# A change to a kernel

A Trainium2 kernel in Tile for eight cores. Each change is traced through the code before it is run; then its result is given, and at the end why.

## The inputs

From the reference program:

~~~python
D_MODEL = 1024
BATCH = 1
SEQ = 2048
DEPTH = 1
CHUNK = 64
CONV_A_GROUPS = 8
CONV_A_GROUP_DIM = D_MODEL // 16
CONV_A_DIM = CONV_A_GROUPS * CONV_A_GROUP_DIM
CONV_A_WIDTH = 3
DN_HEADS = 4
DN_HEAD_DIM = D_MODEL // 8
DN_DIM = DN_HEADS * DN_HEAD_DIM
DN_CONV_WIDTH = 4
MIX_DIM = CONV_A_DIM + DN_DIM
IN_PROJ_DIM = 3 * CONV_A_DIM + 4 * DN_DIM + 2 * DN_HEADS
N_GROUPS = 4
EXPERTS_PER_GROUP = 8
N_EXPERTS = N_GROUPS * EXPERTS_PER_GROUP
TOP_K = 2
EXPERT_FF = D_MODEL // 2
MOE_BLOCK = 128
EPS = 1e-6
kernel_name = "hybrid_conv_deltanet_hmoe_block"
_drawn_inputs = setup_float32
def setup_float32(seed: int = 0) -> dict:
    key = jax.random.key(0)
    ks = jax.random.split(key, 18)
    f32 = jnp.float32
    def normal(k, shape, scale):
        return jax.random.normal(k, shape, f32) * scale
    def gain(k, shape):
        return 1.0 + 0.05 * jax.random.normal(k, shape, f32)
    dt = jnp.exp(jax.random.uniform(ks[7], (DEPTH, DN_HEADS), f32, math.log(1e-3), math.log(1e-1)))
    return {
        "x": normal(ks[0], (BATCH, SEQ, D_MODEL), 1.0),
        "mix_norm_g": gain(ks[1], (DEPTH, D_MODEL)),
        "w_in": normal(ks[2], (DEPTH, D_MODEL, IN_PROJ_DIM), D_MODEL ** -0.5),
        "conv_a_w": normal(ks[3], (DEPTH, CONV_A_WIDTH, CONV_A_DIM), CONV_A_WIDTH ** -0.5),
        "conv_a_norm_g": gain(ks[4], (DEPTH, CONV_A_DIM)),
        "dn_conv_w": normal(ks[5], (DEPTH, DN_CONV_WIDTH, 3 * DN_DIM), DN_CONV_WIDTH ** -0.5),
        "dn_a_log": jnp.log(jax.random.uniform(ks[6], (DEPTH, DN_HEADS), f32, 1.0, 16.0)),
        "dn_dt_bias": dt + jnp.log(-jnp.expm1(-dt)),
        "dn_norm_g": gain(ks[8], (DEPTH, DN_HEAD_DIM)),
        "w_out": normal(ks[9], (DEPTH, MIX_DIM, D_MODEL), MIX_DIM ** -0.5),
        "ffn_norm_g": gain(ks[10], (DEPTH, D_MODEL)),
        "router_group_w": normal(ks[11], (DEPTH, D_MODEL, N_GROUPS), D_MODEL ** -0.5),
        "router_expert_w": normal(ks[12], (DEPTH, D_MODEL, N_EXPERTS), D_MODEL ** -0.5),
        "w_gate": normal(ks[13], (DEPTH, N_EXPERTS, D_MODEL, EXPERT_FF), D_MODEL ** -0.5),
        "w_up": normal(ks[14], (DEPTH, N_EXPERTS, D_MODEL, EXPERT_FF), D_MODEL ** -0.5),
        "w_down": normal(ks[15], (DEPTH, N_EXPERTS, EXPERT_FF, D_MODEL), EXPERT_FF ** -0.5),
        "final_norm_g": gain(ks[16], (D_MODEL,)),
    }
def setup_float32(seed=0):
    import zlib
    import numpy as np
    out = dict(_drawn_inputs(seed))
    spreads = {}
    factors = {}
    for name, (base, spread) in spreads.items():
        noise = np.random.default_rng([zlib.crc32(name.encode()), seed]).standard_normal(out[name].shape)
        drawn = base * np.exp(spread * noise) if base else spread * noise
        out[name] = __import__('jax').numpy.asarray(drawn.astype(out[name].dtype))
    for name, factor in factors.items():
        out[name] = (out[name] * factor).astype(out[name].dtype)
    return out
def setup_inputs():
    return {k: jnp.asarray(v).astype(jnp.bfloat16) for k, v in setup_float32(0).items()}
~~~

## The kernel

This version passes the check below. Parts that the changes do not touch are left out, as marked.

~~~python
import ml_dtypes
import numpy as np
import concourse.bass as bass
from concourse import mybir
from concourse.libnrt import ArmIdentity
from concourse.replica_groups import get_dma_mask_from_physical
from concourse.kernels.custom_comms.mesh import tile_mesh_allgather_device, tile_mesh_einops_device
F32 = mybir.dt.float32
BF = mybir.dt.bfloat16
I32 = mybir.dt.int32
U32 = mybir.dt.uint32
AF = mybir.ActivationFunctionType
OP = mybir.AluOpType
# ... lines 14 to 28 left out
def _consts():
# ... lines 30 to 36 left out
    for l in range(7):
# ... lines 38 to 40 left out
        lev.append(m + ident)
# ... lines 42 to 52 left out
def kernel(tc, ins, outs):
    nc = tc.nc
    out = outs[0]
    V, S, T, G = nc.vector, nc.scalar, nc.tensor, nc.gpsimd
# ... lines 57 to 78 left out
    ):
        def ps(shape, dt=F32):
            return psp.tile(shape, dt, name="bank", tag="bank")
# ... lines 82 to 84 left out
        G.dma_start(out=identt[:], in_=d_identb[:, :])
        identb = identt[:, 0:128]
# ... lines 87 to 97 left out
        nc.sync.dma_start(out=core[:], in_=d_core[bass.ds(pid, 1), :].to_broadcast([128, 2]))
        vecB = keep.tile([17, 128], BF, name="vecB")
        G.dma_start(out=vecB[0:12, :], in_=ins["conv_a_w"][0].rearrange("j (n p) -> (j n) p", p=128))
        G.dma_start(out=vecB[12:16, :], in_=row128(ins["conv_a_norm_g"][0]))
        G.dma_start(out=vecB[16:17, :], in_=ins["dn_norm_g"][0:1, :])
# ... lines 103 to 108 left out
        sel = keep.tile([128, sel_np.shape[1]], F32, name="sel")
        ident = sel[:, 0:128]
        ucum = sel[:, 128:256]
        selb = keep.tile([128, selb_np.shape[1]], BF, name="selb")
        ustrb = selb[:, 128:256]
        blkb = selb[:, 1152:1280]
# ... lines 115 to 117 left out
        small = keep.tile([128, small_np.shape[1]], F32, name="small")
# ... lines 119 to 123 left out
        wmoe = {}
        def silu2(out, e, src):
            S.activation(e, src, AF.Tanh, scale=0.5)
            V.scalar_tensor_tensor(out, e, 1.0, src, OP.add, OP.mult)
        def behind(i, after, reason):
            if after is not None:
                tc.add_manual_dep(i.ins, after.ins.name, mybir.DependencyInfo(mybir.DependencyClass.Sync, mybir.DependencyReason.DATA), reason=reason)
        def load_moe(names, into=None, eng=nc.sync, after=None, **kw):
            for j, nm in enumerate(names):
                kind, m = nm[:2], int(nm[2])
                src = {"wg": "w_gate", "wu": "w_up", "wd": "w_down"}[kind]
                kt = 4 if kind == "wd" else 8
                if into is None:
                    wmoe[nm] = keep.tile([128, kt, 4096 // kt], BF, name=nm, **kw)[:]
                else:
                    wmoe[nm] = into[:, j * 4096:j * 4096 + 4096].rearrange("p (k f) -> p k f", k=kt)
                i = eng.dma_start(out=wmoe[nm], in_=ins[src][0, m].rearrange("(k p) f -> p k f", p=128))
                behind(i, after, "rows of the first wave go first")
        with tc.sbuf_pool(name="p1", bufs=1) as p1, tc.sbuf_pool(name="wk", bufs=2) as wk, tc.manual_schedule(engines={nc.scalar.engine, nc.tensor.engine, nc.sync.engine}):
# ... lines 143 to 147 left out
            G.dma_start(out=adt[:, 0, :], in_=ins["dn_a_log"][0:1, :].to_broadcast([128, 4]))
            G.dma_start(out=adt[:, 1, :], in_=ins["dn_dt_bias"][0:1, :].to_broadcast([128, 4]))
            G.dma_start(out=sel[:], in_=d_sel[:, :])
            G.dma_start(out=selb[:], in_=d_selb[:, :])
            zt = p1.tile([128, 1024], BF, name="zt")
            G.memset(zt[:], 0.0)
# ... lines 154 to 160 left out
            for i in range(9):
                T.matmul(warm[:], lhsT=onesb[:], rhs=onesb[:].unsqueeze(1).to_broadcast([128, 4, 128]), start=True, stop=True)
# ... lines 163 to 165 left out
            junk = wk.tile([128, 1024], BF, name="junk", tag="rs")
            vT_ps = ps([128, 56], BF)
            T.transpose(vT_ps[:], vecA[:], identb[0:56, 0:56])
            vT = keep.tile([128, 56], F32, name="vT")
            V.tensor_copy(vT[:], vT_ps[:])
            for i in range(6):
                T.matmul(warm2[:], lhsT=onesb[:], rhs=onesb[:].unsqueeze(1).to_broadcast([128, 4, 128]), start=True, stop=True)
# ... lines 173 to 176 left out
            def mk_diag(n, eng):
                for j in range(4):
                    eng.tensor_scalar(diag(j, n), identb, vT[:, 8 + j * 12 + n:9 + j * 12 + n], None, OP.mult)
            for n in (4, 5, 6, 7, 0, 1):
                mk_diag(n, G)
# ... lines 182 to 187 left out
            for k in range(8):
                T.transpose(tph[:, k, 0:3], xh[:, k * 128:(k + 1) * 128], identb[0:3, 0:3])
            S.activation(junk[:], xs[:, 0, :], AF.Square, accum_out=st[:, 0:1])
            jh = wk.tile([128, 1024], BF, name="jh", tag="oo")
# ... lines 192 to 195 left out
            T.matmul(hsum[:, 0:3], lhsT=st[0:96, 2:3].to_broadcast([96, 128]), rhs=hmask[:], start=True, stop=True)
            for t in range(2):
                S.activation(st[:, t:t + 1], st[:, t:t + 1], AF.Ln, scale=1.0 / 1024, bias=eps_t[:, 0:1])
                S.activation(st[:, t:t + 1], st[:, t:t + 1], AF.Exp, scale=-0.5)
            S.activation(rh[:, 0:3], hsum[:, 0:3], AF.Ln, scale=1.0 / 1024, bias=eps_t[:, 0:1])
            S.activation(rh[:, 0:3], rh[:, 0:3], AF.Exp, scale=-0.5)
            for t in range(2):
                V.tensor_scalar(hn[:, t, :], xs[:, t, :], st[:, t:t + 1], None, OP.mult)
            for t in range(2):
                tpa, tpb = ps([128, 5, 128], BF), ps([128, 3, 128], BF)
                for k in range(8):
                    T.transpose(tpa[:, k, :] if k < 5 else tpb[:, k - 5, :], hn[:, t, k * 128:(k + 1) * 128], identb)
                for i in range(3 * t):
                    T.matmul(warm2[:], lhsT=onesb[:], rhs=onesb[:].unsqueeze(1).to_broadcast([128, 4, 128]), start=True, stop=True)
                V.tensor_tensor(hT[:, 0:5, 3 + t * 128:131 + t * 128], tpa[:],
                                vT[:, 0:5].unsqueeze(2).to_broadcast([128, 5, 128]), OP.mult)
                for k in range(5, 8):
                    S.activation(hT[:, k, 3 + t * 128:131 + t * 128], tpb[:, k - 5, :], AF.Copy, scale=vT[:, k:k + 1])
            hx = p1.tile([128, 8, 4], F32, name="hx")
            V.tensor_tensor(hx[:, :, 0:3], tph[:, :, 0:3], vT[:, 0:8].unsqueeze(2).to_broadcast([128, 8, 3]), OP.mult)
            V.scalar_tensor_tensor(hT[:, :, 0:3], hx[:, :, 0:3], core[:, 0:1], rh[:, 0:3].unsqueeze(1).to_broadcast([128, 8, 3]), OP.mult, OP.mult)
            def proj(g, m):
                pp = ps([128, 260])
                for k in range(8):
                    T.matmul(pp[:, 0:259], lhsT=wt[g][:, k, m * 128:(m + 1) * 128], rhs=hT[:, k, 0:259], start=(k == 0), stop=(k == 7))
                return pp
# ... lines 222 to 226 left out
            def conv_cp(n):
                pp = pjs[n]
                pjs[n] = wk.tile([128, 260], BF, name="pj", bufs=4)
                S.copy(pjs[n][:, 0:259], pp[:, 0:259])
# ... lines 231 to 233 left out
            def conv_b(n):
# ... lines 235 to 237 left out
                th = wk.tile([128, 260], F32, name="th", tag="th")[:, 0:256]
                silu2(qkv[:, n, :], th, cp[:])
                if n < 8:
                    sqs[n] = wk.tile([128, 256], BF, name="sq", bufs=4)
# ... lines 242 to 259 left out
            V.tensor_tensor(col3(tmp), ba[:, :, 4:8], adt[:, 1:2, :].to_broadcast([128, 2, 4]), OP.add)
# ... lines 261 to 265 left out
            V.scalar_tensor_tensor(col(tmp2), col(tmp), 0.0, col(tmp2), OP.max, OP.add)
            V.scalar_tensor_tensor(col3(gg), col3(tmp2), -1.0, ea[:].unsqueeze(1).to_broadcast([128, 2, 4]), OP.mult, OP.mult)
            conv_a(4)
            S.activation(col(beta), col(beta), AF.Tanh, scale=0.5)
            V.tensor_scalar(col(beta), col(beta), 0.5, 0.5, OP.mult, OP.add)
# ... lines 271 to 293 left out
            def zero_part(w):
                nc.sync.dma_start(out=part[w][0:1024, :].rearrange("(t p) d -> p t d", p=128), in_=zt[:].unsqueeze(1).to_broadcast([128, 8, 1024]))
# ... lines 296 to 308 left out
            V.scalar_tensor_tensor(col(R1c), col(lnk), 0.5, col(Gc), OP.mult, OP.add)
            R1s = split3(R1c)
            V.scalar_tensor_tensor(col(tmp2), col(lnk), -0.5, col(Gc), OP.mult, OP.add)
# ... lines 312 to 317 left out
            G.tensor_copy(DT, identb.unsqueeze(1).to_broadcast([128, 8, 128]))
            G.tensor_copy(D, identb.unsqueeze(1).to_broadcast([128, 8, 128]))
            vbk = sub(pxa, 0, 256)
            kd = keep.tile([128, 8, 128], BF, name="kd", tag="t8", bufs=1)
            def bc(c, t):
                return sm[:, c, t * 4:t * 4 + 4].unsqueeze(2).to_broadcast([128, 4, 128])
# ... lines 324 to 327 left out
            S.activation(col(tmp), col(lnk), AF.Exp, scale=-0.5)
# ... lines 329 to 331 left out
            for t in range(2):
# ... lines 333 to 336 left out
                kks.append(kk)
            for t in range(2):
                r1 = ps([128, 4, 128])
                for h in range(4):
                    u = t * 4 + h
                    T.matmul(r1[:, h, :], lhsT=identb, rhs=m_str, start=True, stop=False)
                    for j in range(3):
                        T.matmul(r1[:, h, :], lhsT=R1s[:, j, u:u + 1].to_broadcast([128, 128]), rhs=identb, start=False, stop=(j == 2))
                r1s.append(r1)
            conv_p(10)
            conv_p(11)
            for t in range(2):
                e1 = ee[:, t]
                for h in range(4):
                    u = t * 4 + h
                    S.activation(e1[:, h, :], r1s[t][:, h, :], AF.Exp, bias=sm[:, Gc, u:u + 1], scale=-1.0)
# ... lines 353 to 360 left out
            def prep_kt(t):
                us = slice(t * 4, t * 4 + 4)
                kps = ps([128, 4, 128], BF)
                for h in range(4):
                    T.transpose(kps[:, h, :], qkv[:, 4 + h, t * 128:(t + 1) * 128], identb)
                V.tensor_tensor(vbk[:, us, 128:256], kps[:], bc(skb, t), OP.mult)
                V.tensor_tensor(kd[:, us, :], kps[:], bc(skd, t), OP.mult)
            def prep_v(t):
                us = slice(t * 4, t * 4 + 4)
                kps = ps([128, 4, 128], BF)
                for h in range(4):
                    T.transpose(kps[:, h, :], qkv[:, 8 + h, t * 128:(t + 1) * 128], identb)
                V.tensor_tensor(vbk[:, us, 0:128], kps[:], bc(hb, t), OP.mult)
            r2s = {}
            def prep_r_p(t):
                r2s[t] = ps([128, 4, 128])
                for h in range(4):
                    u = t * 4 + h
                    for j in range(3):
                        T.matmul(r2s[t][:, h, :], lhsT=R2s[0][:, j, u:u + 1].to_broadcast([128, 128]), rhs=identb, start=(j == 0), stop=(j == 2))
            def prep_r(t):
# ... lines 382 to 386 left out
                e2, e3 = ee[:, t], wk.tile([128, 4, 128], F32, name="e3", tag="oo")[:]
# ... lines 388 to 394 left out
                G.tensor_tensor(qd[:, us, :], qkv[:, 0:4, tsl], e3, OP.mult)
# ... lines 396 to 403 left out
            def z_tile(m, pp=None):
                pp = pp or proj(6, m)
                th = wk.tile([128, 260], F32, name="th", tag="th")[:, 0:256]
                silu2(z2[:, m, :], th, pp[:, 3:259])
# ... lines 408 to 417 left out
            for l in range(7):
                s = 1 << l
                if l:
                    Q = sub(pxb, 1024 + l % 3 * 1024, 128)
                    G.tensor_copy(Q, identb.unsqueeze(1).to_broadcast([128, 8, 128]))
                else:
                    Q = DT
                mask = halves(selb[:, 256 + l * 128:384 + l * 128].unsqueeze(1).to_broadcast([128, 4, 128]), s, True)
                iod = halves(identb.unsqueeze(1), s, True)[:, 0]
                for t in range(2):
                    us = slice(t * 4, t * 4 + 4)
                    pq = ps([128, 4, 64 // s, s])
                    for h in range(4):
                        u = t * 4 + h
                        T.matmul(pq[:, h], lhsT=Ln_[:, u, :], rhs=halves(DT[:, u:u + 1, :], s, True)[:, 0] if l else iod, start=True, stop=l > 0)
                        if not l:
                            T.matmul(pq[:, h], lhsT=identb, rhs=iod, start=False, stop=True)
                    V.tensor_tensor(halves(Q[:, us, :], s, True), pq[:], mask, OP.mult)
                if l == 0:
                    for t in range(2):
                        us = slice(t * 4, t * 4 + 4)
                        V.tensor_tensor(Ln_[:, us, :], Ln_[:, us, :], identb.unsqueeze(1).to_broadcast([128, 4, 128]), OP.add)
                filler()
                for t in range(2):
                    us = slice(t * 4, t * 4 + 4)
                    if l:
                        p2 = ps([128, 4, 64 // s, s])
                        for h in range(4):
                            u = t * 4 + h
                            T.matmul(p2[:, h], lhsT=D[:, u, :], rhs=halves(Q[:, u:u + 1, :], s, True)[:, 0], start=True, stop=True)
                        S.copy(halves(DT[:, us, :], s, True), p2[:])
                    if l < 6:
# ... lines 450 to 453 left out
                        (S.copy if l else V.tensor_copy)(halves(D[:, us, :], s, False), p3[:])
# ... lines 455 to 459 left out
            for u2 in (0, 2, 1, 3):
                pu = ps([128, 2, 256])
                for i in range(2):
                    u = u2 * 2 + i
                    T.matmul(pu[:, i, :], lhsT=DT[:, u, :], rhs=vbk[:, u, :], start=True, stop=True)
                S.copy(uw[:, u2 * 2:u2 * 2 + 2, :], pu[:])
# ... lines 466 to 468 left out
            for h2 in range(2):
# ... lines 470 to 480 left out
                S.copy(N0[:, h2 * 2:h2 * 2 + 2, :], pn[:])
            mn = p1.tile([128, 4, 256], BF, name="mn", tag="yT")
            for h in range(4):
# ... lines 484 to 487 left out
                (S.copy if h % 2 == 0 else V.tensor_copy)(mn[:, h, :], pm[:])
# ... lines 489 to 493 left out
            def s_step(r):
                psd = ps([128, 2, 128])
                psa = ps([128, 2, 128])
                for h in range(2, 4):
                    T.matmul(psa[:, h - 2, :], lhsT=identb, rhs=mnv[:, r, h, 128:256], start=True, stop=False)
# ... lines 499 to 501 left out
                S.copy(Sall[:, r + 1, 256:512].rearrange("p (h f) -> p h f", h=2), psa[:])
                V.tensor_tensor(Sall[:, r + 1, 0:256].rearrange("p (h f) -> p h f", h=2), psd[:], mnv[:, r, 0:2, 128:256], OP.add)
            load_w(1)
            nc.sync.dma_start(out=w_out[:], in_=ins["w_out"][0].rearrange("(k p) n -> p k n", p=128))
            G.dma_start(out=small[:], in_=d_small[:, :])
            G.dma_start(out=wr_b[:, :, 0:4], in_=ins["router_group_w"][0].rearrange("(k p) n -> p k n", p=128))
            G.dma_start(out=wr_b[:, :, 4:36], in_=ins["router_expert_w"][0].rearrange("(k p) n -> p k n", p=128))
            G.dma_start(out=gf8[:], in_=row128(ins["ffn_norm_g"][0]))
            G.dma_start(out=gfb[:], in_=ins["ffn_norm_g"][0:1, :].to_broadcast([128, 1024]))
            G.dma_start(out=gfin[:], in_=ins["final_norm_g"][:].unsqueeze(0).to_broadcast([128, 1024]))
# ... lines 512 to 514 left out
            T.transpose(vB_ps[:], vecB[:], identb[0:17, 0:17])
            vB = keep.tile([128, 17], F32, name="vB")
            V.tensor_copy(vB[:], vB_ps[:])
            yc = [p1.tile([128, 4, 128], F32, name=f"yc{t}") for t in range(2)]
            phs = {}
            def a_hc_p(m2, t, g):
                pp = ps([128, 2, 131])
                for i in range(2):
                    m = m2 * 2 + i
                    for k in range(8):
                        T.matmul(pp[:, i, :], lhsT=wt[g][:, k, m * 128:(m + 1) * 128], rhs=hT[:, k, t * 128:t * 128 + 131], start=(k == 0), stop=(k == 7))
                phs[m2, t, g] = pp
            def a_hc_v(m2, t):
                ac = wk.tile([128, 2, 131], F32, name="ac", tag="th")
                S.copy(ac[:], phs[m2, t, 2][:])
                ch = wk.tile([128, 2, 131], F32, name="ch", tag="th")
                pin(t, V.tensor_tensor(ch[:], phs[m2, t, 0][:], ac[:], OP.mult))
                for i in range(2):
                    m = m2 * 2 + i
                    if t:
                        S.activation(yc[t][:, m, :], ch[:, i, 1:129], AF.Copy, scale=vB[:, m:m + 1])
                    else:
                        V.tensor_scalar(yc[t][:, m, :], ch[:, i, 1:129], vB[:, m:m + 1], None, OP.mult)
                    for j in range(1, 3):
                        V.scalar_tensor_tensor(yc[t][:, m, :], ch[:, i, 1 + j:129 + j], vB[:, 4 * j + m:4 * j + m + 1], yc[t][:, m, :], OP.mult, OP.add)
            def a_hc(m2, t):
                a_hc_p(m2, t, 0)
                a_hc_p(m2, t, 2)
                a_hc_v(m2, t)
            def pin(t, ins):
                if t:
                    tc.keep_in_program_order(ins)
            pbs = {}
            def a_b_p(t):
                pbs[t] = ps([128, 4, 128])
                for m in range(4):
                    for k in range(8):
                        T.matmul(pbs[t][:, m, :], lhsT=wt[1][:, k, m * 128:(m + 1) * 128], rhs=hT[:, k, 3 + t * 128:131 + t * 128], start=(k == 0), stop=(k == 7))
            def a_b_v(t):
                V.tensor_tensor(yc[t][:], yc[t][:], pbs[t][:], OP.mult)
            def a_b(t):
                a_b_p(t)
                a_b_v(t)
            def rstd_bc(src, n, lhs):
                sq = wk.tile([128, 4, 128], BF, name="sqn")
                S.activation(sq[:], src, AF.Square)
                pv = ps([128, 4, 128])
                T.matmul(pv[:], lhsT=lhs, rhs=sq[:], start=True, stop=True)
                def rest():
                    rs = wk.tile([128, 4, 128], F32, name="rs", tag="rs")
                    S.activation(rs[:], pv[:], AF.Ln, scale=1.0 / n, bias=eps_t[:, 0:1])
# ... lines 566 to 573 stand in the diff
            def lnq_cols():
                S.activation(col3(lnq), ssp[0][:], AF.Ln, bias=eps_t[:, 1:2])
                V.scalar_tensor_tensor(col(R2c), col(lnq), -0.5, col(Gc), OP.mult, OP.add)
                V.tensor_scalar(col(R2c), col(R2c), float(np.log(128.0 ** -0.5)), None, OP.add)
                return split3(R2c)
            BT = p1.tile([128, 2, 4, 128], BF, name="BT")
            Sin = p1.tile([128, 4, 128], BF, name="Sin")
            b1 = p1.tile([128, 4, 128], BF, name="b1", tag="M1T")
            hg = p1.tile([128, 1], F32, name="hg")
            V.tensor_scalar(hg[:], vB[:, 16:17], 0.5, None, OP.mult)
            def map_q(t):
                pb = ps([128, 4, 128])
                for h in range(4):
                    T.matmul(pb[:, h, :], lhsT=uw[:, t * 4 + h, 128:256], rhs=AT[:, t * 4 + h, :], start=True, stop=True)
                V.tensor_tensor(b1[:] if t else BT[:, 0], qd[:, t * 4:t * 4 + 4, :], pb[:], OP.subtract)
            def map_q2():
                pc = ps([128, 4, 128])
                for h in range(4):
                    T.matmul(pc[:, h, :], lhsT=M0[:, h, :], rhs=b1[:, h, :], start=True, stop=True)
                S.copy(BT[:, 1], pc[:])
            pos = {}
            def heads(t):
                pos[t] = ps([128, 4, 128])
                for h in range(4):
                    T.matmul(pos[t][:, h, :], lhsT=uw[:, t * 4 + h, 0:128], rhs=AT[:, t * 4 + h, :], start=True, stop=False)
                    if t:
                        T.matmul(pos[t][:, h, :], lhsT=N0[:, h, :], rhs=b1[:, h, :], start=False, stop=False)
                    T.matmul(pos[t][:, h, :], lhsT=Sin[:, h, :], rhs=BT[:, t, h, :], start=False, stop=True)
            def heads_out(t, rs):
                oo = wk.tile([128, 4, 128], F32, name="oo", tag="oo")
                V.scalar_tensor_tensor(oo[:], pos[t][:], hg[:, 0:1], rs[:], OP.mult, OP.mult)
                V.tensor_tensor(yT[:, 4:8, t * 128:t * 128 + 128], oo[:], z2[:, :, t * 128:t * 128 + 128], OP.mult)
            x2 = keep.tile([128, 2, 1024], F32, name="x2", tag="x2")
            xo = {}
            def out_proj(t, nh, ks):
# ... lines 609 to 613 left out
                if not fresh:
                    V.tensor_tensor(x2[:, t, nh * 512:(nh + 1) * 512], xo[t, nh][:], xs[:, t, nh * 512:(nh + 1) * 512], OP.add)
# ... lines 616 to 620 left out
            def route_w():
                gps2 = ps([128, 128], BF)
                T.transpose(gps2[:, 0:8], gf8[:], identb[0:8, 0:8])
                V.tensor_copy(gfT[:], gps2[:, 0:8])
                V.tensor_tensor(wr[:], wr_b[:], gfT[:].unsqueeze(2).to_broadcast([128, 8, 36]), OP.mult)
                V.memset(lg[:], -BIG)
            def route(t, xT, junk2, pool):
                for kh in range(2):
                    tp = ps([128, 4, 128])
                    for k in range(4):
                        T.transpose(tp[:, k, :], x2[:, t, (kh * 4 + k) * 128:(kh * 4 + k + 1) * 128], ident)
                    if kh == 0:
                        V.tensor_copy(xT[:, kh * 4:kh * 4 + 4, :], tp[:])
                    else:
                        S.copy(xT[:, kh * 4:kh * 4 + 4, :], tp[:])
                yield
                S.activation(junk2, x2[:, t, :], AF.Square, accum_out=st2[:, t:t + 1])
                S.activation(st2[:, t:t + 1], st2[:, t:t + 1], AF.Ln, scale=1.0 / 1024, bias=eps_t[:, 0:1])
                S.activation(st2[:, t:t + 1], st2[:, t:t + 1], AF.Exp, scale=-0.5)
# ... lines 640 to 657 left out
                V.tensor_tensor(ml[:], ml[:], lg[:, t, 8:40], OP.add)
# ... lines 659 to 666 left out
                V.tensor_scalar(sc[:, 6:7], sc[:, 5:6], 1.0, sc[:, 2:3], OP.add, OP.mult)
# ... lines 668 to 676 left out
            rows = keep.tile([1, 2], I32, name="rows")
            first = {}
            def slots(w, pool):
# ... lines 680 to 682 left out
                eq = pool.tile([128, 2, 4, 8], F32, name="eq", **({"tag": "sq", "bufs": 4} if pool is wk else {"bufs": 1}))
# ... lines 684 to 687 left out
                V.tensor_tensor(msk[:], eqf[:, 0, :], eqf[:, 1, :], OP.add)
# ... lines 689 to 691 left out
                tot = pool.tile([128, 2, 32], F32, name="tot", **({"tag": "sq", "bufs": 4} if pool is wk else {"bufs": 1}))
                V.tensor_copy(tot[:].rearrange("p a f -> p (a f)"), pr[:])
                inc = pool.tile([128, 32], F32, name="inc", bufs=1)
                V.tensor_tensor_scan(inc[:], small[:, 0:32], tot[:, 1, :], 0.0, OP.mult, OP.add)
                rk = pool.tile([128, 32], F32, name="rk", bufs=1)
                V.tensor_tensor(rk[:], inc[:], tot[:, 1, :], OP.subtract)
                V.tensor_tensor(rk[:], rk[:], tot[:, 0, :], OP.add)
                rsel = pool.tile([128, 2, 32], F32, name="rsel", **({"tag": "sq", "bufs": 4} if pool is wk else {"bufs": 1}))
                V.tensor_tensor(rsel[:], eqf, rk[:].unsqueeze(1).to_broadcast([128, 2, 32]), OP.mult)
                rc = keep.tile([128, 2, 8], F32, name=f"rc{w}")
                V.tensor_reduce(rc[:], rsel[:].rearrange("p c (m r) -> p c r m", m=4), AX.X, OP.add)
# ... lines 703 to 707 left out
                for c in range(2):
                    for f, src in enumerate((small[:, 32:40], small[:, 40:48], ghi[:, c, :], glo[:, c, :])):
                        V.tensor_tensor(rv[:, c * 8:c * 8 + 8, f, :], eq[:, c, :, :].rearrange("p m r -> p r m"), src.unsqueeze(2).to_broadcast([128, 8, 4]), OP.mult)
                used = pool.tile([1, 4], F32, name="used", bufs=1)
                V.tensor_scalar(used[:], inc[0:1].rearrange("p (m r) -> p m r", r=8)[:, :, 7], 128.0, -1.0, OP.min, OP.add)
# ... lines 713 to 717 left out
                V.tensor_tensor(usei[:, 0:2], usei[:, 0:2], usei[:, 2:4], OP.bitwise_or)
                V.tensor_tensor(rows[:, w:w + 1], usei[:, 0:1], usei[:, 1:2], OP.bitwise_or)
                cmx = pool.tile([128, 1], F32, name="cmx", bufs=1)
                V.tensor_reduce(cmx[:], inc[:].rearrange("p (m r) -> p m r", r=8)[:, :, 7], AX.X, OP.max)
                over = pool.tile([128, 7], F32, name="over", bufs=1)
                V.tensor_scalar(over[:], small[:, 33:40], cmx[:, 0:1], None, OP.is_lt)
                ovs = pool.tile([128, 1], F32, name="ovs", bufs=1)
                V.tensor_reduce(ovs[:], over[:], AX.X, OP.add)
                V.tensor_copy(npass[:, w:w + 1], ovs[0:1, :])
                return rc, rv
            def table(rc, rv, ob, pool, sfx="", pi=None):
                for i in range(16):
                    V.tensor_scalar(ob[:, i, :], iotab, rc[:, i // 8, i % 8:i % 8 + 1], None, OP.is_equal)
                pi = ps([128, 4, 4])[:] if pi is None else pi
                for i in range(16):
                    T.matmul(pi.rearrange("p f a -> p (f a)"), lhsT=ob[:, i, :], rhs=rv[:, i, :, :].rearrange("p f a -> p (f a)"), start=(i == 0), stop=(i == 15))
                sl = pool.tile([128, 4, 4], F32, name="sl" + sfx, bufs=1)
                V.tensor_copy(sl[:], pi)
                id1 = pool.tile([128, 4], F32, name="id1" + sfx, bufs=1)
                V.scalar_tensor_tensor(id1[:], sl[:, 0, :], -1.0, sl[:, 1, :], OP.add, OP.add)
                gidx = (pool if sfx == "x" else keep).tile([128, 4], I32, name="gidx" + sfx)
                V.tensor_scalar(gidx[:], id1[:], 0.0, None, OP.max)
                emp = pool.tile([128, 4], F32, name="emp" + sfx, bufs=1)
                V.tensor_scalar(emp[:], id1[:], 0.0, small[:, 80:81], OP.is_lt, OP.mult)
                sidx = (pool if sfx == "x" else keep).tile([128, 4], I32, name="sidx" + sfx)
                V.tensor_tensor(sidx[:], id1[:], emp[:], OP.add)
                gat = (pool if sfx == "x" else keep).tile([128, 4], F32, name="gat" + sfx)
                V.tensor_tensor(gat[:], sl[:, 2, :], sl[:, 3, :], OP.add)
                V.tensor_scalar(gat[:], gat[:], 0.5, None, OP.mult)
                return gidx, sidx, gat
            last = {}
# ... lines 749 to 754 stand in the diff
                if 1 <= i < 5:
                    conv_b(i - 1)
                if i == 5:
                    V.tensor_copy(Sall[:, 1, :].rearrange("p (h f) -> p h f", h=4), mnv[:, 0, :, 128:256])
                    s_step(1)
                    tc.keep_in_program_order(S.preload_act_table_set("natural_log_exp_and_others"))
                    a_hc(0, 0)
                if i >= 2:
                    conv_c(i - 2)
            R2s = [lnq_cols()]
            fill = [lambda: a_hc(1, 0), lambda: prep_r(0), lambda: prep_q(0), lambda: (a_b_p(0), map_q(0), a_b_v(0)), lambda: route_w()]
            for r in range(2, 7):
                s_step(r)
                fill.pop(0)()
            V.tensor_copy(Sin[:].rearrange("p h f -> p (h f)"), Sall[:, bass.ds(vpid, 1), :].rearrange("p a f -> p (a f)"))
            a_hc_p(0, 1, 0)
            a_norm(0)
            heads(0)
            a_hc_p(0, 1, 2)
            rest = rstd_bc(pos[0][:], 128.0, onesb[:])
            for nh in range(2):
                out_proj(0, nh, range(4))
            heads_out(0, rest())
            for nh in range(2):
                out_proj(0, nh, range(4, 8))
            late = keep.tile([128, 8192], BF, name="late", tag="t16")
            load_moe(["wu2", "wd2"], into=late)
            zero_part(1)
            scr = keep.tile([128, 4096], BF, name="scr", tag="pxb")
            xT0 = scr[:, 0:2048].bitcast(F32).rearrange("p (k f) -> p k f", k=8)
            ob0 = scr[:, 2048:4096].rearrange("p (i f) -> p i f", i=16)
            junk0 = wk.tile([128, 1024], BF, name="junk0", tag="rs")
            rt = route(0, xT0, junk0[:], wk)
            next(rt)
            next(rt)
            prep_r_p(1)
            next(rt)
            next(rt)
            send(0)
            a_hc_p(1, 1, 0)
            prep_r(1)
            a_hc_p(1, 1, 2)
            prep_q(1)
            a_b_p(1)
            map_q(1)
            map_q2()
            rcv0 = slots(0, wk)
            heads(1)
            rs1 = rstd_bc(pos[1][:], 128.0, onesb[:])()
            tab = [table(*rcv0, ob0, wk, "0")]
            warm3 = ps([128, 512])
            for i in range(6):
                T.matmul(warm3[:], lhsT=onesb[:], rhs=onesb[:].unsqueeze(1).to_broadcast([128, 4, 128]), start=True, stop=True)
            X0 = keep.tile([128, 4, 1024], BF, name="X0", tag="t8", bufs=1)
            Xs = {(0, m): gather(0, m, tab[0][0], X0[:, m, :]) for m in range(4)}
            heads_out(1, rs1)
            for nh in range(2):
                out_proj(1, nh, range(4, 8))
# ... lines 813 to 860 stand in the diff
                    py = ps([128, 512])
                    for f in range(4):
                        T.matmul(py[:], lhsT=act[:, f, :], rhs=wmoe[f"wd{m}"][:, f, nh * 512:(nh + 1) * 512], start=(f == 0), stop=(f == 3))
                    if nh == 0:
                        S.activation(y[:, 0:512], py[:], AF.Copy, scale=gat[:, m:m + 1])
                    else:
                        V.tensor_scalar(y[:, 512:1024], py[:], gat[:, m:m + 1], None, OP.mult)
                G.indirect_dma_start(out=part[w][:, :], out_offset=bass.IndirectOffsetOnAxis(ap=sidx[:, m:m + 1].bitcast(U32), axis=0), in_=y[:], in_offset=None, compute_op=OP.add)
            def overflow(w, bk, rc, rv):
                n = nc.values_load(npass[0:1, w:w + 1], min_val=0, max_val=7)
                with tc.If(n > 0):
                    with tc.For_i(0, n, 1):
                        V.tensor_scalar(rc[:], rc[:], -128.0, None, OP.add)
                        gi, si, ga = table(rc, rv, w2.tile([128, 16, 128], BF, name="ob", tag="ob"), w2, "x", bk[0][:, 0:16].rearrange("p (f a) -> p f a", f=4))
                        with tc.For_i(0, 4, 1) as m:
                            wgu = keep.tile([128, 2, 8, 512], BF, name="wgu", tag="wout")
                            buf = p2.tile([128, 8192], BF, name="buf", tag="finA")
                            wd = buf[:, 0:4096].rearrange("p (k f) -> p k f", k=4)
                            X = buf[:, 4096:5120]
                            XT = buf[:, 5120:6144].rearrange("p (k f) -> p k f", k=8)
                            act = buf[:, 6144:6656]
                            actT = buf[:, 6656:7168].rearrange("p (k f) -> p k f", k=4)
                            y = buf[:, 7168:8192]
                            for j, (dst, src) in enumerate(((wgu[:, 0], "w_gate"), (wgu[:, 1], "w_up"), (wd, "w_down"))):
                                nc.sync.dma_start(out=dst, in_=ins[src][0, bass.ds(m, 1)].rearrange("e (k p) f -> p (e k) f", p=128))
                            cix = w2.tile([128, 2], I32, name="cix")
                            cga = w2.tile([128, 1], F32, name="cga")
                            V.tensor_copy(cix[:, 0:1], gi[:, bass.ds(m, 1)])
                            V.tensor_copy(cix[:, 1:2], si[:, bass.ds(m, 1)])
                            V.tensor_copy(cga[:], ga[:, bass.ds(m, 1)])
                            G.indirect_dma_start(out=X, out_offset=None, in_=hall[w][:, :], in_offset=bass.IndirectOffsetOnAxis(ap=cix[:, 0:1].bitcast(U32), axis=0))
                            tp = bk[0][:].bitcast(BF).rearrange("p (k f) -> p k f", k=8)
                            for k in range(8):
                                T.transpose(tp[:, k, :], X[:, k * 128:(k + 1) * 128], identb)
                            V.tensor_copy(XT, tp)
                            pp = bk[1:]
                            for j in range(2):
                                for k in range(8):
                                    T.matmul(pp[j][:], lhsT=XT[:, k, :], rhs=wgu[:, j, k, :], start=(k == 0), stop=(k == 7))
                            th = X.bitcast(F32)
                            S.activation(th, pp[0][:], AF.Tanh, scale=0.5)
                            V.scalar_tensor_tensor(th, th, 1.0, pp[0][:], OP.add, OP.mult)
                            V.tensor_tensor(act, th, pp[1][:], OP.mult)
                            tq = tp[:, 0:4, :]
                            for f in range(4):
                                T.transpose(tq[:, f, :], act[:, f * 128:(f + 1) * 128], identb)
# ... lines 907 to 912 left out
                            G.indirect_dma_start(out=part[w][:, :], out_offset=bass.IndirectOffsetOnAxis(ap=cix[:, 1:2].bitcast(U32), axis=0), in_=y, in_offset=None, compute_op=OP.add)
            def warm(n):
                pw = ps([128, 512])
                for i in range(n):
                    T.matmul(pw[:], lhsT=onesb[:], rhs=onesb[:].unsqueeze(1).to_broadcast([128, 4, 128]), start=True, stop=True)
            rcvs = {}
            def pieces(w):
                flat = keep.tile([128, 8192], BF, name="rcv", tag=("wout", "t16")[w])
                rcvs[w] = [(o, n, flat[:, 8 * o:8 * (o + n)].rearrange("p (r d) -> p r d", r=8)) for o, n in (((0, 512), (512, 512)), ((0, 512), (512, 256), (768, 256)))[w]]
                return [rc for _, _, rc in rcvs[w]]
# ... lines 923 to 929 left out
            st3 = p2.tile([128, 4], F32, name="st3")
            def final(t):
# ... lines 932 to 934 left out
                xg = w2.tile([128, 2, 512], F32, name="xg", tag="ob")
                xgf = xg[:].rearrange("p c d -> p (c d)")
                for j, (o, n, rc) in enumerate(rcv):
                    xr = x2[:, t, o:o + n]
                    pf = ps([128, 512])
                    for r in range(8):
                        T.matmul(pf[:, 0:n], lhsT=identb, rhs=rc[:, r, :], start=(r == 0), stop=(r == 7))
                    V.tensor_tensor(xr, xr, pf[:, 0:n], OP.add)
                    junk3 = w2.tile([128, 512], BF, name="junk3", tag="th2")
                    S.activation(junk3[:, 0:n], xr, AF.Square, accum_out=st3[:, j:j + 1])
                    V.tensor_tensor(xgf[:, o:o + n], xr, gfin[:, o:o + n], OP.mult)
                V.tensor_reduce(st3[:, 3:4], st3[:, 0:len(rcv)], AX.X, OP.add)
                S.activation(st3[:, 2:3], st3[:, 3:4], AF.Ln, scale=1.0 / 1024, bias=eps_t[:, 0:1])
                S.activation(st3[:, 2:3], st3[:, 2:3], AF.Exp, scale=-0.5)
                fin = w2.tile([128, 2, 512], BF, name="fin", tag="fin")
                S.activation(fin[:, 0], xg[:, 0], AF.Copy, scale=st3[:, 2:3])
                V.tensor_scalar(fin[:, 1], xg[:, 1], st3[:, 2:3], None, OP.mult)
                return fin
            def tail():
                finA = p2.tile([128, 2, 8, 512], BF, name="finA", tag="finA")
                dst = [[finA[:, nh] for nh in range(2)], [keep.tile([128, 8, 512], BF, name="finB", tag="win", bufs=3)[:] for nh in range(2)]]
                fins = [final(0)]
                with tc.collective(replica_groups=GROUPS, shared_outs=pieces(1) + dst[0] + dst[1], sems=7, stream="tail") as cc:
                    exchange(1, cc)
                    for t in range(2):
                        if t == 1:
                            warm(28)
                            fins.append(final(1))
                        for arm in tc.SwitchCoreId([mybir.EngineType.Pool], n=ARMS):
                            me = arm.logical % 8
                            root = arm.logical - me
                            if me:
                                to = PLACE[root]
                                for nh in range(2):
                                    cc.remote_dma(dst[t][nh][:, me, :], fins[t][:, nh], remote_sem=cc.sems[3 + 2 * t + nh], pid=to.pnc, routing_id=to.rid, dma_engine_mask=_route(arm.logical, root))
                            else:
                                for nh in range(2):
                                    cc.wait_inc(cc.sems[3 + 2 * t + nh], sum(_route(root + r, root).bit_count() for r in range(1, 8)), acquire=[dst[t][nh]])
                with tc.If(pid == 0):
                    for t in range(2):
                        ov = out[0].rearrange("(r t p) (c d) -> t c p r d", r=8, t=2, c=2)[t]
# ... lines 976 to 995 stand in the diff
                nxt = seq[i + 1] if i < 7 else None
                if i == 1:
                    rcv1 = slots(1, w2)
                if i == 3:
                    for j in range(2):
                        gate_up_t(1, j, Xs[1, j])
                        if j == 0:
# ... lines 1003 to 1009 stand in the diff
                    down(w, m, acts[w, m], tab[w][1], tab[w][2])
                if i == 1:
                    tab.append(table(*rcv1, w2.tile([128, 16, 128], BF, name="ob", tag="ob"), w2, "1"))
                    for j in range(4):
                        Xs[1, j] = gather(1, j, tab[1][0], w2.tile([128, 1024], BF, name="X", bufs=4)[:])
                if i == 2:
                    load_shapes(1)
                    V.tensor_tensor(npass[:, 2:3], npass[:, 0:1], npass[:, 1:2], OP.add)
                    some = nc.values_load(npass[0:1, 2:3], min_val=0, max_val=14)
                    with tc.If(some > 0):
                        bk = [ps([128, 512]) for _ in range(3)]
                        overflow(0, bk, *rcv0)
                        overflow(1, bk, *rcv1)
            tail()
~~~

## The check

Each version is built for the chip and then run in the instruction-level simulator with its race detector on. The run must end, and the outputs must be finite and agree with the reference within bounds. A version can fail by a data race, a semaphore race, a deadlock, NaN or inf, wrong values, a read of memory that it has not written, or a refusal by the build. The simulator fills memory that was never written with NaN and refuses most reads of bytes that still belong to an earlier tile. Tile gives a tile its slot at its first write; tiles of one tag take their slots in the order in which the code first writes them, while other ready work may be reordered; a deadlock over slots is found when the kernel is built.

## Change 1, to the kernel above

~~~diff
--- before.py
+++ after.py
@@ -566,8 +566,8 @@
                     S.activation(rs[:], rs[:], AF.Exp, scale=-0.5)
                     return rs
                 return rest
-            def a_norm(t):
-                rs = rstd_bc(yc[t][:], 64.0, blkb)()
+            def a_norm(t, rest=None):
+                rs = (rest or rstd_bc(yc[t][:], 64.0, blkb))()
                 for m in range(4):
                     V.scalar_tensor_tensor(yT[:, m, t * 128:t * 128 + 128], yc[t][:, m, :], vB[:, 12 + m:13 + m], rs[:, m, :], OP.mult, OP.mult)
             yT = p1.tile([128, 8, 256], BF, name="yT", tag="yT")
@@ -749,6 +749,45 @@
             def gather(w, m, gidx, X):
                 last[w] = G.indirect_dma_start(out=X, out_offset=None, in_=hall[w][:, :], in_offset=bass.IndirectOffsetOnAxis(ap=gidx[:, m:m + 1].bitcast(U32), axis=0))
                 return X
+            shapes = {(w, m): T.shape_register(w * 4 + m) for w in range(2) for m in range(4)}
+            zrow = wk.tile([1, 128], BF, name="zrow", bufs=1)
+            G.memset(zrow[:], 0.0)
+            def load_shapes(w):
+                n = nc.values_load(rows[0:1, w:w + 1], engines=(nc.tensor.engine,), min_val=0, max_val=2 ** 31 - 1)
+                T.move_shape([shapes[w, m] for m in range(4)], [[(1, ((n >> (7 * m)) & 127) + 1)] for m in range(4)])
+            gbank = []
+            XTs = {}
+            def clear_banks(m):
+                for _ in range(2):
+                    gbank.append(ps([128, 4, 128]))
+                    T.matmul(gbank[-1][:], lhsT=zrow[:], rhs=zrow[:].unsqueeze(1).to_broadcast([1, 4, 128]), start=True, stop=True)
+            def gate_up_t(w, m, X, XT=None, engs=(S.copy, V.tensor_copy)):
+                if XT is None:
+                    XT = w2.tile([128, 8, 128], BF, name="XT")[:]
+                for kh in range(2):
+                    tp = ps([128, 4, 128], BF)
+                    for k in range(4):
+                        T.transpose(tp[:, k, :], X[:, (kh * 4 + k) * 128:(kh * 4 + k + 1) * 128], identb)
+                    engs[kh](XT[:, kh * 4:kh * 4 + 4, :], tp[:])
+                XTs[w, m] = XT
+            def gate_up_mm(w, m):
+                def live(ap):
+                    return ap.shape_from_register(shapes[w, m])
+                for wn, pp in zip((f"wg{m}", f"wu{m}"), gbank[m % 2 * 2:m % 2 * 2 + 2]):
+                    for f in range(4):
+                        for k in range(8):
+                            T.matmul(live(pp[:, f, :]), lhsT=wmoe[wn][:, k, f * 128:(f + 1) * 128], rhs=live(XTs[w, m][:, k, :]), start=(k == 0), stop=(k == 7))
+            def gate_up_act(w, m):
+                pg, pu = gbank[m % 2 * 2:m % 2 * 2 + 2]
+                th = w2.tile([128, 4, 128], F32, name="th2")
+                S.activation(th[:], pg[:], AF.Tanh, scale=0.5)
+                V.scalar_tensor_tensor(th[:], th[:], 1.0, pg[:], OP.add, OP.mult)
+                act = w2.tile([128, 4, 128], BF, name="act", bufs=3)
+                V.tensor_tensor(act[:], th[:], pu[:], OP.mult)
+                return act
+            def gate_up(w, m):
+                gate_up_mm(w, m)
+                return gate_up_act(w, m)
             for i in range(6):
                 if i < 4:
                     conv_a(i)
@@ -813,48 +852,18 @@
             a_hc_v(0, 1)
             a_hc_v(1, 1)
             a_b_v(1)
-            a_norm(1)
+            gate_up_t(0, 0, Xs[0, 0], wk.tile([128, 8, 128], BF, name="XT0", tag="oo")[:])
+            rest = rstd_bc(yc[1][:], 64.0, blkb)
+            load_shapes(0)
+            clear_banks(0)
+            gate_up_mm(0, 0)
+            a_norm(1, rest)
+            gate_up_t(0, 1, Xs[0, 1], X0[:, 0, :].rearrange("p (k f) -> p k f", k=8), (S.copy, S.copy))
             for nh in range(2):
                 out_proj(1, nh, range(4))
             load_moe(["wg2"], after=last[0], tag="pxb")
             load_moe(["wg3", "wu3", "wd3"], after=last[0], tag="win", bufs=3)
         with tc.sbuf_pool(name="p2", bufs=1) as p2, tc.sbuf_pool(name="w2", bufs=2) as w2, tc.manual_schedule(engines={nc.scalar.engine, nc.tensor.engine, nc.gpsimd.engine}):
-            shapes = {(w, m): T.shape_register(w * 4 + m) for w in range(2) for m in range(4)}
-            zrow = p2.tile([1, 128], BF, name="zrow")
-            G.memset(zrow[:], 0.0)
-            def load_shapes(w):
-                n = nc.values_load(rows[0:1, w:w + 1], engines=(nc.tensor.engine,), min_val=0, max_val=2 ** 31 - 1)
-                T.move_shape([shapes[w, m] for m in range(4)], [[(1, ((n >> (7 * m)) & 127) + 1)] for m in range(4)])
-            gbank = [ps([128, 4, 128]) for _ in range(4)]
-            XTs = {}
-            def gate_up_t(w, m, X):
-                XT = w2.tile([128, 8, 128], BF, name="XT")
-                for kh in range(2):
-                    tp = ps([128, 4, 128], BF)
-                    for k in range(4):
-                        T.transpose(tp[:, k, :], X[:, (kh * 4 + k) * 128:(kh * 4 + k + 1) * 128], identb)
-                    (V.tensor_copy if kh else S.copy)(XT[:, kh * 4:kh * 4 + 4, :], tp[:])
-                XTs[w, m] = XT
-            def gate_up(w, m, X, shape):
-                def live(ap):
-                    return ap.shape_from_register(shape)
-                if (w, m) not in XTs:
-                    gate_up_t(w, m, X)
-                XT = XTs[w, m]
-                pg, pu = gbank[m % 2 * 2:m % 2 * 2 + 2]
-                if (w, m) in ((0, 0), (0, 1)):
-                    for pp in (pg, pu):
-                        T.matmul(pp[:], lhsT=zrow[:], rhs=zrow[:].unsqueeze(1).to_broadcast([1, 4, 128]), start=True, stop=True)
-                for wn, pp in ((f"wg{m}", pg), (f"wu{m}", pu)):
-                    for f in range(4):
-                        for k in range(8):
-                            T.matmul(live(pp[:, f, :]), lhsT=wmoe[wn][:, k, f * 128:(f + 1) * 128], rhs=live(XT[:, k, :]), start=(k == 0), stop=(k == 7))
-                th = w2.tile([128, 4, 128], F32, name="th2")
-                S.activation(th[:], pg[:], AF.Tanh, scale=0.5)
-                V.scalar_tensor_tensor(th[:], th[:], 1.0, pg[:], OP.add, OP.mult)
-                act = w2.tile([128, 4, 128], BF, name="act", bufs=3)
-                V.tensor_tensor(act[:], th[:], pu[:], OP.mult)
-                return act
             def down(w, m, act, sidx, gat):
                 y = w2.tile([128, 1024], BF, name="y", bufs=4)
                 for nh in range(2):
@@ -976,20 +985,18 @@
                         for nh in range(2):
                             nc.sync.dma_start(out=ov[nh, :, 0, :], in_=fins[t][:, nh])
                             nc.sync.dma_start(out=ov[nh, :, 1:8, :], in_=dst[t][nh][:, 1:8, :])
-            load_shapes(0)
             xT1 = w2.tile([128, 8, 128], F32, name="xT", tag="ob")
             junk1 = w2.tile([128, 1024], BF, name="junk2", tag="fin")
             acts = {}
             rt = route(1, xT1, junk1[:], w2)
-            next(rt)
-            gate_up_t(0, 0, Xs[0, 0])
-            next(rt)
-            next(rt)
-            acts[0, 0] = gate_up(0, 0, Xs[0, 0], shapes[0, 0])
-            gate_up_t(0, 1, Xs[0, 1])
+            for _ in range(3):
+                next(rt)
+            clear_banks(1)
+            gate_up_mm(0, 1)
+            acts[0, 0] = gate_up_act(0, 0)
             next(rt)
             send(1)
-            acts[0, 1] = gate_up(0, 1, Xs[0, 1], shapes[0, 1])
+            acts[0, 1] = gate_up_act(0, 1)
             seq = [(w, m) for w in range(2) for m in range(4)]
             for i in range(8):
                 w, m = seq[i]
@@ -1003,7 +1010,7 @@
                             down(w, m, acts[w, m], tab[w][1], tab[w][2])
                             combine(w)
                 if i > 0 and nxt:
-                    acts[nxt] = gate_up(*nxt, Xs[nxt], shapes[nxt])
+                    acts[nxt] = gate_up(*nxt)
                 if i not in (2, 3) and i < 6:
                     gate_up_t(*seq[i + 2], Xs[seq[i + 2]])
                 if i != 3:
~~~

### Trace

1. The diff, in order.
 - `a_norm` gains an optional `rest`.
 - The definitions `shapes`, `zrow`, `load_shapes`, `gbank`, `XTs` and the gate_up functions move into the `p1`/`wk` block. `zrow` changes from `p2.tile` to `wk.tile(..., bufs=1)`. `gbank` becomes a list filled by `clear_banks`, two PSUM banks per call.
 - The end of the first block gains `gate_up_t(0, 0)` into `XT0` (tag "oo"), `load_shapes(0)`, `clear_banks(0)`, `gate_up_mm(0, 0)` and `gate_up_t(0, 1)` into `X0[:, 0, :]`.
 - The old definitions leave the `p2`/`w2` block.
 - The second block calls `clear_banks(1)`, `gate_up_mm(0, 1)` and the two `gate_up_act` calls.
 - The loop calls `gate_up(*nxt)`.

2. `a_norm`: does t=0 still work? `(rest or rstd_bc(...))()` builds its own `rest` for t=0. For t=1 the Square and the `pv` matmul come early, and Ln/Exp come at `a_norm(1, rest)`. `pv` stays live across `gate_up_mm(0, 0)`, and its writer precedes its reader. Closed.

3. Bank indices. After `clear_banks(0)` the list has length 2, and `gbank[0:2]` serves m=0. After `clear_banks(1)` it has length 4, and `gbank[2:4]` serves m=1. Later m=2 takes 0:2 and m=3 takes 2:4. `gate_up_mm(0, 2)` comes at i=1, after `gate_up_act(0, 0)`, so the previous contents have been consumed. Closed.

4. Are unwritten PSUM columns read? `gate_up_act` reads all of `pg[:]`, while `live` writes only the routed columns. Each bank gets a full [128, 4, 128] fp32 write of zeros, 2048 bytes, one bank, before its first use. The `start=(k == 0)` of each f clears bits, not data, as the Trainium skill's PSUM page states, and the f groups run one after another. Finite data remains.

5. `XT0`: [128, 8, 128] bf16 is 2048 bytes, equal to `oo` [128, 4, 128] F32 in the same tag. It is written by `S.copy` and `V.tensor_copy`, and read by `gate_up_mm(0, 0)` before the block ends. Its slot waits for an older "oo" tile whose readers on V need nothing from the new code. Closed.

6. `X0[:, 0, :]` as the XT of (0, 1): does it overwrite a live X? Its only reader is the transposes of `gate_up_t(0, 0)`, earlier on T. The new source is `X0[:, 1, :]`, a different 2048 bytes. `X0` is a `keep` tile, so `gate_up_mm(0, 1)` in the second block reads a tile that is still allocated. Tile orders the S writes after the T reads.

7. `load_shapes(0)`: `rows[:, 0:1]` is written in `slots(0, wk)`, which is called earlier. The registers 0 to 3 are used by (0, m) only, and `load_shapes(1)` at i=2 fills 4 to 7 before `gate_up(1, 0)` at i=3. Closed.

8. Are XTs present without the removed fallback? (0, 2) is made at i=0 and used at i=1. (0, 3) is made at i=1 and used at i=2. (1, 0) and (1, 1) are made at i=3, with (1, 0) used at i=3 and (1, 1) at i=4. (1, 2) is made at i=4 and used at i=5. (1, 3) is made at i=5 and used at i=6. All are present. The loads of `wg0`, `wu0`, `wg1` and `wu1` are in lines left out; nothing printed places them late.

9. PSUM slots at the end of the first block: two `xo` banks, `pv`, two `gbank` and a `tp` give about six. The bank count of the pool is left out. The `phs` and `pbs` banks are consumed by `a_hc_v` and `a_b_v` before this point. In the second block four `gbank` and three `bk` are held, as many as before the change.

10. `zrow`: who holds those bytes at each read? The tile comes from `wk`, whose `with` ends before `with tc.sbuf_pool(name="p2", bufs=1) as p2, tc.sbuf_pool(name="w2", bufs=2) as w2`. `clear_banks(0)` reads it inside the block, after `G.memset(zrow[:], 0.0)`. `clear_banks(1)` is called in the second block, and its two matmuls take `lhsT=zrow[:]` and `rhs=zrow[:]` after the pool has closed. The old `zrow` lived in `p2`, the pool in which it was read. Of the other values printed that cross this boundary, `X0`, `sidx`, `gat`, `rc` and `x2` are all `keep` tiles. `zrow` is the only new crossing from `wk`.

11. What follows? A tile's release depends on all its accessors, so the release of `zrow` stands after the matmuls of `clear_banks(1)`. The space of `wk` goes over to `p2`/`w2` only with its releases. In the second block T runs in program order (`tc.manual_schedule` lists `nc.tensor.engine`). The code first runs `rt = route(1, xT1, junk1[:], w2)` and three `next(rt)`. The first writes `xT1`, a `w2` tile, through `V.tensor_copy(xT[:, kh * 4:kh * 4 + 4, :], tp[:])` and `S.copy`. `junk1` is another `w2` tile written by S.

12. Is there a cycle? `xT1` needs `w2` space, and that space, if it covers `zrow`, needs the matmuls of `clear_banks(1)`. In the code's order those come after the three `next(rt)`, whose left-out logits lines presumably read `xT1` on T. Then T cannot reach `clear_banks(1)` before `xT1` is written, and `xT1` cannot get its slot before T reaches it. If instead the space is handed over at the pool's end without regard to the late reader, the 128 zeros belong to a new tile and the matmul is a stale read. If only the exact 256 bytes count, and they lie under a tile written late such as `finA`, the kernel could run. The addresses cannot be formed from the printed lines.

13. Weighing. The indices, banks, shapes and XT buffers close. The one open fault is the read of `zrow` by `clear_banks(1)` outside its pool. By per-tile release on all accessors the likeliest form is a slot deadlock at the build, with a stale read as the second form. A lucky layout would let it pass. The forecast is a deadlock, held with moderate confidence.

Verdict before the run: it deadlocks (chance of passing: 36 in 100).

### Result

The version deadlocked.

~~~text
concourse.bass_interp.DeadlockException: Deadlock detected!
Core 0, ins I-1956, BassTilePoolBoundary (release boundary of pool wk) from kernel.py::142 deadlocked waiting for instruction I-2014, InstMatmult from kernel.py::763 to complete in instruction I-1956
Core 0, ins I-1956, BassTilePoolBoundary (release boundary of pool wk) from kernel.py::142 deadlocked waiting for instruction I-2016, InstMatmult from kernel.py::763 to complete in instruction I-1956
Core 0, ins I-1961, BassTilePoolBoundary (alloc boundary of pool w2) from kernel.py::866 deadlocked waiting for instruction I-1956, BassTilePoolBoundary (release boundary of pool wk) from kernel.py::142 to complete in instruction I-1961
Core 0, ins I-1974, InstTensorCopy from kernel.py::633 deadlocked waiting for instruction I-1961, BassTilePoolBoundary (alloc boundary of pool w2) from kernel.py::866 to complete in instruction I-1974
Core 0, ins I-1980, InstTensorCopy from kernel.py::635 deadlocked waiting for instruction I-1961, BassTilePoolBoundary (alloc boundary of pool w2) from kernel.py::866 to complete in instruction I-1980
Core 0, ins I-1981, InstActivation from kernel.py::637 deadlocked waiting for instruction I-1961, BassTilePoolBoundary (alloc boundary of pool w2) from kernel.py::866 to complete in instruction I-1981
Core 0, ins I-1981, InstActivation from kernel.py::637 deadlocked waiting for instruction I-1980, InstTensorCopy from kernel.py::635 to start in instruction I-1981
Core 0, ins I-1982, InstActivation from kernel.py::638 deadlocked waiting for instruction I-1981, InstActivation from kernel.py::637 to complete in instruction I-1982
Core 0, ins I-1983, InstActivation from kernel.py::639 deadlocked waiting for i
~~~

## Trying a fix

Steps 10 to 12 found it: I-1956, the release of `wk`, waits for I-2014 and I-2016, the `clear_banks(1)` matmuls on `zrow`; I-1961, the `w2` allocation, waits for I-1956, and I-1974 and I-1980, which write `xT1`, wait for I-1961. The message is cut at I-1983.

~~~diff
--- before.py
+++ after.py
@@ -751,5 +751,5 @@
                 return X
             shapes = {(w, m): T.shape_register(w * 4 + m) for w in range(2) for m in range(4)}
-            zrow = wk.tile([1, 128], BF, name="zrow", bufs=1)
+            zrow = keep.tile([1, 128], BF, name="zrow", bufs=1)
             G.memset(zrow[:], 0.0)
             def load_shapes(w):
~~~

In `keep`, `zrow` outlives both blocks, so the release of `wk` no longer waits for a matmul of the second block. The row costs 256 bytes: `wk` gives them up in the first block, and `p2` already did in the second, so both totals stay level. `XT0` is read only inside the first block. A PSUM slot shortage or a late weight load behind the left-out lines could still show; both look unlikely. Chance of passing: 87 in 100.

The patched version passed the check.

The run confirms that `zrow` in `keep` cures the fault; the patched version was not run on a chip. The whole change stays and no order is added. The price is 256 bytes of `keep` held past their last read. A second zero row made in `p2` for `clear_banks(1)` would be another place to mend; it was not tried. The pass shows that the space suffices. The forecast's level totals compare with two versions, change 1 in the first block and the kernel before it in the second; against either one alone, the other block holds 256 bytes more. What the forecast says of PSUM slots and weight loads guessed at left-out lines.

## Why change 1 failed

The rule, as the message shows it: by default a pool's space passes on only after every access to its tiles, late ones included. Before the change `zrow` lived in `p2`, the pool open at all its reads, so no release waited for a matmul of a later block. The link from the `route` work back to the tensor queue lies in left-out lines.

On a chip. The build stops while the instructions are being ordered, so no program exists and nothing reaches a chip.

The trace in hindsight. The forecast of a deadlock was right, and by the real cause. The result settles step 12's doubt: the boundary of the whole pool waits, so the layout of 256 bytes does not matter, and step 13's "A lucky layout would let it pass" is false. Step 10's "the only new crossing from `wk`" holds: `XT0` is a `wk` tile too, but `gate_up_mm(0, 0)` reads it inside the first block. Step 5 looks only at readers on V: the tag "oo" also holds the `e3` of `prep_r(1)`, by the printed lines two tiles before `XT0`, and its printed reader is `G.tensor_tensor(qd[:, us, :], ...)`. Its conclusion is unharmed, since that read needs nothing from the new code either. Step 9's bank count and step 12's "presumably read `xT1` on T" rested on left-out lines; the patched version's pass shows that the banks suffice.

To carry over. When a tile moves to a pool that closes earlier, list every later call that reads it, closures included; a read after the `with` holds that pool's release, and by default deadlocks if it is queued behind work needing a later pool on that pool's bytes.
